# A change to a kernel

A Trainium2 kernel in raw Bass. Each change is traced through the code before it is run; then its result is given, and at the end why.

## The inputs

From the reference program:

~~~python
D_MODEL = 1024
BATCH = 1
SEQ = 256
DEPTH = 2
GRID_W = 64
CTX_LEN = 256
EPS = 1e-6
F32 = jnp.float32
MLA_HEADS = 4
MLA_Q_RANK = 256
MLA_KV_RANK = 128
MLA_NOPE = 64
MLA_ROPE = 32
MLA_V = 64
MLA_QK = MLA_NOPE + MLA_ROPE
Q_BLOCK = 128
ROPE_BASE = 10000.0
HG_HEADS = 4
HG_DK = 64
HG_DV = 64
ML_HEADS = 4
ML_DK = 64
ML_DV = 64
RT_HEADS = 4
RT_DK = 64
RT_DV = 64
CHUNK = 64
N_BRANCH = 4
BRANCH_W = 256
D_FF = 4 * D_MODEL
IN_SIZES = (
    MLA_Q_RANK, MLA_KV_RANK, MLA_ROPE,
    HG_HEADS * HG_DK, HG_HEADS * HG_DV, HG_HEADS * HG_DK, HG_HEADS * HG_DK, HG_HEADS * HG_DV,
    ML_HEADS * ML_DK, ML_HEADS * ML_DK, ML_HEADS * ML_DV, ML_HEADS * ML_DV, 4 * ML_HEADS,
    RT_HEADS * RT_DK, RT_HEADS * RT_DK, RT_HEADS * RT_DV, RT_HEADS * RT_DV,
    N_BRANCH * D_MODEL,
)
IN_WIDTH = sum(IN_SIZES)
kernel_name = 'hybrid_mla_hgrn2_mlstm_retention_dit'
~~~

The reference program's inputs, by name, type and shape:

~~~text
x: float32 [1, 256, 1024]
c: float32 [1, 1024]
ctx: float32 [1, 256, 1024]
c_ctx: float32 [1024]
w_mod: float32 [2, 1024, 6144]
b_mod: float32 [2, 6144]
norm1_g: float32 [2, 1024]
norm2_g: float32 [2, 1024]
w_in: float32 [2, 1024, 7856]
mla_qa_g: float32 [2, 256]
mla_kva_g: float32 [2, 128]
w_uq: float32 [2, 256, 384]
w_ukv: float32 [2, 128, 512]
mla_qn_g: float32 [2, 96]
mla_kn_g: float32 [2, 96]
hg_lb_raw: float32 [2, 256]
hg_norm_g: float32 [2, 64]
ml_gate_b: float32 [2, 16]
ml_norm_g: float32 [2, 64]
rt_decay_logit: float32 [2, 2, 4]
rt_norm_g: float32 [2, 64]
w_branch: float32 [2, 4, 256, 1024]
w_out: float32 [2, 1024, 1024]
w_ff1: float32 [2, 1024, 4096]
w_ff2: float32 [2, 4096, 1024]
~~~

## The kernel

This version passes the check below. Parts that the changes do not touch are left out, as marked.

~~~python
from contextlib import ExitStack
import concourse.bass as bass
from concourse import mybir
ALU = mybir.AluOpType
ACT = mybir.ActivationFunctionType
F32 = mybir.dt.float32
F32R = mybir.dt.float32r
BF16 = mybir.dt.bfloat16
U16 = mybir.dt.uint16
AX_X = mybir.AxisListType.X
P = 128
D = 1024
KD = D // P
LAT = 256
T = 512
DEPTH = 2
HEADS = 4
HD = 64
QK = 96
EPS = 1e-6
LEVELS = [1, 2, 4, 8, 16, 32, 64]
ROTATING = 6
CONSTS = 3
MERGES = [(l, n, m) for l in range(DEPTH) for n in (2 - 1, 2, 3, 0) for m in range(KD)]
SLOTS = 3
SLOT = KD * 256 + 2 * 256
IN_COLS = {
    "ql": (0, 256), "kv": (256, 416),
    "hq": (416, 672), "hv": (672, 928), "hff": (928, 1184), "hfb": (1184, 1440), "hg": (1440, 1696),
    "mq": (1696, 1952), "mk": (1952, 2208), "mv": (2208, 2464), "mo": (2464, 2720), "mg": (2720, 2736),
    "rq": (2736, 2992), "rk": (2992, 3248), "rv": (3248, 3504), "rg": (3504, 3760),
}
GATES0 = 3760
MLA, HG, ML, RT = range(4)
FILL = {
    0: [("hg", 0), ("hg", 1)],
    1: [("mq", 0)], 2: [("mq", 1)], 4: [("mk", 0)], 8: [("mk", 1)],
    16: [("mv", 0), ("mv", 1)], 32: [("mv", 2), ("mv", 3)], 64: [("mo", 0)],
    128: [("mo", 1)],
}
class Signal:
    def __init__(self, sem, reached):
        self.sem, self.reached, self.count, self.events = sem, reached, 0, {}
    def up(self, event):
        self.count += 1
        self.events[event] = self.count
        return self.sem, 1
    def at(self, event):
        if self.reached and event not in self.reached:
            raise KeyError(event)
        return self.sem, self.reached.get(event, 1)
def extra(l, stage, i):
# ... lines 53 to 72 stand in the diff
ML_FILL = (5, 6, 7)
def rt_fill(l, n):
    return (n,) if l == 0 else (2 * n, 2 * n + 1)
PARTED = [("in", n) for n in ("hff", "hfb", "hv", "hg", "mq", "mk", "mv", "mo", "rq", "rk", "rv", "rg")]
PARTED += [("gate", HG, j) for j in range(4)] + [("in", "kv"), ("in", "ql")]
PARTED += [("gate", n, j) for n in (ML, RT, MLA) for j in range(4)] + [("out", b) for b in range(4)]
VALUES = ("hv", "mv", "rv")
FF_STEPS = 4 * KD
def part_key(l, part):
    return (part[0], l) + part[1:]
def part_product(l, part):
    kind, j = part[0], part[-1]
    if kind == "in":
        return j, l, 3 if j in VALUES else 1
    return ("wo", l, 2 * j + 1) if kind == "out" else ("gt", l, part[1], 2 * j + 1)
def before_part(l, part):
    n = PARTED.index(part) - 2
    if n >= 0:
        return part_product(l, PARTED[n])
    return part_product(l - 1, PARTED[n]) if l else None
def next_part(part):
    return PARTED[PARTED.index(part) + 1]
def ff_block(l, f):
    half, i = divmod(f, 2 * KD)
    return ("ff1", l, KD * half + i) if i < KD else ("ff2", l, i - KD, half)
def ff_product(l, f, j=1):
    kind, _, b, *half = ff_block(l, f)
    return ("f1", l, 2 * b + j) if kind == "ff1" else ("f2", l, b, half[0])
def gate_blocks(l, n, js=range(4)):
    return [key for j in js for key in [("gate", l, n, j)] + extra(l, "gate", (n, j))]
def weight_plan():
    plan = []
    for l in range(DEPTH):
        for n in ("hff", "hfb", "hq", "hv", "hg", "mq", "mk", "mv", "mo", "rq", "rk", "rv", "rg"):
            plan += [("in", l, n)] + extra(l, "in", n)
        plan += gate_blocks(l, HG)
        plan += [("in", l, "kv"), ("in", l, "ql")] + gate_blocks(l, ML, [0]) + [("up", l)]
        plan += gate_blocks(l, ML, [1, 2, 3])
        for n in (RT, MLA):
            plan += gate_blocks(l, n)
        plan += [("out", l, b) for b in range(4)]
        plan += [ff_block(l, 0), ff_block(l, 1)]
        for f in range(FF_STEPS):
            plan += ([ff_block(l, f + 2)] if f + 2 < FF_STEPS else []) + extra(l, "ff", f)
    return plan
# ... lines 118 to 135 left out
def build(nc, io, reached):
    with ExitStack() as ctx:
# ... lines 138 to 273 left out
        s_row = signal("modulation_rows")
        s_mod = signal("modulation")
# ... lines 276 to 320 left out
        def sources(key):
            kind, l = key[0], key[1]
            if kind == "mod":
# ... lines 324 to 367 left out
        def _(pe):
# ... lines 369 to 449 left out
            def modulation(key):
                pack = pack_of(key)
                i = key[2] - pack[1]
                w = weights(pe, key)[:, 0:2048].rearrange("p (k c) -> p k c", k=KD)
                ps = bank(("mrow", pack), fixed=1) if i == 0 else PS[ROTATING + 1]
                modulate_rows(ps, w, i, i == 0, key == pack_end(pack)).then_inc(*product.up(key))
                new_last[key] = key
            def modulation_columns(pack):
                n = pack[2]
                pe.wait_ge(*s_row.at(("row", pack)))
                ps = bank(("mcol", pack))
                for j in range(2):
                    last = pe.matmul(ps[:, j * 2 * n:(j + 1) * 2 * n], mrow[:, j * P:(j + 1) * P], tab("sel")[:, 0:2 * n],
                                     start=True, stop=True)
                last.then_inc(*product.up(("mcol", pack)))
# ... lines 465 to 515 left out
            def merge(l, n, ms=range(KD)):
                nt = T if l == 0 else LAT
                last_round = 1 if l == 0 else 0
                for m in ms:
                    j, i = divmod(m, 2)
                    slot = weights(pe, ("gate", l, n, j))
                    wb = slot[:, 2048:2560].rearrange("p (k c) -> p k c", k=2)
                    parted(("gt", l, n, m), l, ("gate", n, j), i, M_HI, M_LO, nt)
                    if m == 0:
                        pe.wait_ge(*s_og.at(("og", n, l, last_round if n == ML else 1)))
                    dense(("br", l, n, m), wb, i * P, OUT[:, n % 2], 2, nt)
                    if i:
                        new_last[("gate", l, n, j)] = ("br", l, n, m)
                    else:
                        for key in extra(l, "gate", (n, j)):
                            modulation(key)
# ... lines 532 to 583 left out
            def hgrn_values(l):
# ... lines 585 to 588 left out
                for j in range(2):
                    ps = bank(("o", HG, l, j), fixed=j)
# ... lines 591 to 605 left out
                    last.then_inc(*product.up(("o", HG, l, j)))
# ... lines 607 to 646 left out
            def mlstm(l):
# ... lines 648 to 654 left out
                for h in range(HEADS):
# ... lines 656 to 663 left out
                    merge(l, HG, HG_FILL[h])
# ... lines 665 to 698 left out
            def retention_values(l, j):
                pe.wait_ge(*s_rv.at(("prob", l, 2 * j + 1, 2 if l == 0 else 1)))
                ps = bank(("o", RT, l, j), fixed=j)
# ... lines 702 to 710 left out
                last.then_inc(*product.up(("o", RT, l, j)))
# ... lines 712 to 792 left out
            def mla_output(l, j, g, n):
                pe.wait_ge(*s_aa.at(("pt", l, 2 * j + 1, g, 1)))
                ps = bank(("o", MLA, l, j), fixed=j) if g == 0 else PS[ROTATING + j]
# ... lines 796 to 818 left out
                w_hi, w_lo = [w.rearrange("p (k c) -> p k c", k=kt) for w in ff_parts(l, f)]
                x_hi, x_lo = (H_HI, H_LO) if kind == "ff1" else (HID_HI, HID_LO)
                for j in range(width // P):
                    key = ff_product(l, f, j)
                    ps = bank(key)
                    c = slice(j * P, (j + 1) * P)
                    for k in range(kt):
                        if j == 0 and k % (kt // 2) == 0:
                            pe.wait_ge(*s_wlo.at((l, f, k // (kt // 2))))
                        if f % (2 * KD) == KD:
                            pe.wait_ge(*s_f2.at(("hid", l, 16 * half[0] + k)))
                        pe.matmul(ps[:, 0:nt], w_hi[:, k, c], x_hi[:, k, 0:nt], start=(k == 0), stop=False)
                        pe.matmul(ps[:, 0:nt], w_hi[:, k, c], x_lo[:, k, 0:nt], start=False, stop=False)
                        last = pe.matmul(ps[:, 0:nt], w_lo[:, k, c], x_hi[:, k, 0:nt], start=False, stop=(k == kt - 1))
                    last.then_inc(*product.up(key))
            def ff_first(l):
                nt = T if l == 0 else LAT
                tiles = [(f, j, bank(ff_product(l, f, j))) for f in range(2) for j in range(2)]
                for k in range(KD):
                    pe.wait_ge(*s_h.at(("h", l, 1, k)))
                    for f, j, ps in tiles:
                        w_hi, w_lo = [w.rearrange("p (k c) -> p k c", k=KD)[:, k, j * P:(j + 1) * P] for w in ff_parts(l, f)]
                        if j == 0 and k % 4 == 0:
                            pe.wait_ge(*s_wlo.at((l, f, k // 4)))
                        pe.matmul(ps[:, 0:nt], w_hi, H_HI[:, k, 0:nt], start=(k == 0), stop=False)
                        pe.matmul(ps[:, 0:nt], w_lo, H_HI[:, k, 0:nt], start=False, stop=False)
                    pe.wait_ge(*s_hl.at(("hl", l, k)))
                    for f, j, ps in tiles:
                        w_hi = ff_parts(l, f)[0].rearrange("p (k c) -> p k c", k=KD)[:, k, j * P:(j + 1) * P]
                        last = pe.matmul(ps[:, 0:nt], w_hi, H_LO[:, k, 0:nt], start=False, stop=(k == KD - 1))
                        if k == KD - 1:
                            last.then_inc(*product.up(ff_product(l, f, j)))
            pe.wait_ge(s_const.sem, 16 * CONSTS)
            for l in range(DEPTH):
                nt = T if l == 0 else LAT
                rounds = range(2 if l == 0 else 1)
                if l == 0:
                    first_rows(0)
                norm_sum(l, 0)
                first_products(l)
                def fill(tiles):
                    for name, j in tiles:
                        proj(l, name, j)
                        if j == (1 if name in VALUES else 0):
                            for key in extra(l, "in", name):
# ... lines 864 to 870 stand in the diff
                for L in LEVELS:
                    hgrn_level(l, L)
                    fill(FILL[L])
                hgrn_cross(l)
                fill(FILL[128])
                gate_products(l)
                fill([("rq", 0), ("rq", 1)])
                gate_columns(l)
                fill([("rk", 0), ("rk", 1)])
                mlstm_rows(l)
                hgrn_values(l)
                if l == 0:
                    modulation_columns(PACKS[0])
                mlstm_turn(l)
                for j in range(2):
                    proj(l, "rg", j)
                    if j == 0:
                        for i in range(2):
                            branch_sum(HG, l, i)
                merge(l, HG, [0, 1])
                mlstm(l)
                for j in range(2):
                    proj(l, "kv", j)
                for j in range(2):
                    proj(l, "ql", j)
                for g in rounds:
# ... lines 897 to 910 stand in the diff
                    mla_values(l, h, g, n)
                    merge(l, RT, rt_fill(l, n))
                    if n + 1 == len(work):
                        mla_spread(l)
                    if h % 2:
                        mla_output(l, h // 2, g, n)
                merge(l, MLA)
                for b in range(4):
                    for j in range(2):
                        parted(("wo", l, 2 * b + j), l, ("out", b), j, A_HI, A_LO, nt,
                               "a" if b + j == 0 else None)
                        if l == 0 and b + j == 0:
                            modulation_columns(PACKS[2])
                    new_last[("out", l, b)] = ("wo", l, 2 * b + 1)
                norm_sum(l, 1)
                ff_first(l)
                for f in range(1, FF_STEPS):
                    if f > 1:
                        ff_multiply(l, f)
                    if f - 1 in FF_PACKS and l == 0:
                        modulation_columns(FF_PACKS[f - 1])
                    for key in extra(l, "ff", f - 1) if f else []:
                        modulation(key)
        @block.sync
        def _(sp):
            def load(n):
                key = plan[n]
                if n >= SLOTS and blocks_last:
                    last = blocks_last[plan[n - SLOTS]]
                    before = plan[n - SLOTS]
                    user = s_wlo if before[0] in ("ff1", "ff2") and last[0] in range(DEPTH) else product
                    sp.wait_ge(*user.at(last))
                base = (n % SLOTS) * SLOT
                for a, b, src in sources(key):
                    sp.dma_start(ring[:, base + a:base + b], src).then_inc(loaded[n % SLOTS].sem, 16)
            sp.dma_start(csv, io["c"]).then_inc(s_const.sem, 16)
            sp.dma_start(par[:, :], io["params"]).then_inc(s_const.sem, 16)
            sp.dma_start(tf[:, :], io["tables"]).then_inc(s_const.sem, 16)
            for i in range(2):
                sp.dma_start(X[:, 4 * i:4 * i + 4], io["x"][:, 4 * i:4 * i + 4]).then_inc(s_input[i].sem, 16)
            def load_first(i):
                for x in range(2):
                    a = (i + FIRST * x) * 2048
                    sp.dma_start(unit(4 * (2 * i + x), 4), io["w_mod"][0, :, a:a + 2048]).then_inc(s_first[2 * i + x].sem, 16)
# ... lines 955 to 962 left out
            for n in range(3, len(plan)):
                load(n)
                if plan[n][0] == "gate" and plan[n][2:] == (HG, 1):
                    l = plan[n][1]
                    sp.wait_ge(*product.at(("o", HG, l, 1)))
# ... lines 968 to 973 left out
                if plan[n][0] == "gate" and plan[n][2:] == (RT, 2):
                    l = plan[n][1]
                    sp.wait_ge(*s_og.at(("og", RT, l, 1)))
# ... lines 977 to 980 left out
                if plan[n][0] == "up":
                    sp.wait_ge(*s_og.at(("og", HG, plan[n][1], 1)))
# ... lines 983 to 987 left out
        def _(act):
# ... lines 989 to 1028 left out
            def first_rows(i):
                ps = read(act, ("mrow", i))
                freed(("mrow", i), "modulation_rows", ("row", i))
# ... lines 1032 to 1035 left out
            def modulation_rows(pack):
                act.wait_ge(*product.at(pack_end(pack)))
                if PACKS.index(pack):
                    act.wait_ge(*product.at(("mcol", PACKS[PACKS.index(pack) - 1])))
                freed(("mrow", pack), "modulation_rows", ("row", pack))
                act.activation(mrow, PS[ROTATING + 1][:, 0:256], ACT.Copy).then_inc(*s_row.up(("row", pack)))
# ... lines 1042 to 1077 left out
            def merged_high(l, ks):
                nt = T if l == 0 else LAT
                for k in ks:
                    act.wait_ge(*s_ma.at(("acc", l, MLA, k)))
# ... lines 1082 to 1145 left out
            def branch_features(n, l):
# ... lines 1147 to 1151 left out
                if n == HG:
                    part_high(l, ("gate", HG, 0))
# ... lines 1154 to 1172 left out
            def merge(l, n, ms=range(KD)):
                nt = T if l == 0 else LAT
                for m in ms:
                    if m % 2 == 0:
                        part_high(l, next_part(("gate", n, m // 2)))
                    ps = read(act, ("gt", l, n, m))
                    freed(("gt", l, n, m), "merge_gate", ("sg", l, n, m))
                    i = MERGES.index((l, n, m))
                    if i >= 3:
                        before = MERGES[i - 3]
                        act.wait_ge(*(s_mv.at(("mp", *before)) if before[1] == HG else s_ma.at(("acc", *before))))
                    act.activation(SG[:, i % 3, 0:nt], ps[:, 0:nt], ACT.Sigmoid).then_inc(*s_sg.up(("sg", l, n, m)))
                    if n == MLA and m >= 2:
                        merged_high(l, [m - 2])
# ... lines 1187 to 1200 left out
            def mlstm(l):
# ... lines 1202 to 1207 left out
                for h in range(HEADS):
# ... lines 1209 to 1212 left out
                    merge(l, HG, HG_FILL[h])
# ... lines 1214 to 1226 left out
            def mla_latents(l):
                nt = T if l == 0 else LAT
                last_round = 1 if l == 0 else 0
                act.wait_ge(*s_og.at(("og", HG, l, 1)))
# ... lines 1231 to 1273 left out
                    for h in range(HEADS):
                        ps = read(act, ("ahs", l, x, h))
                        if x == 0:
                            act.wait_ge(*product.at(("ahs", l, 1, h)))
                        else:
                            act.wait_ge(*s_av.at(("hn", l, 0, h)))
                        freed(("ahs", l, x, h), "mla_scalar", ("hln", l, x, h))
                        act.activation(AP_[h][0:QK, 0:n], ps[0:QK, 0:n], ACT.Ln, bias=tab("eps", QK))\
                            .then_inc(*s_aa.up(("hln", l, x, h)))
                    for h in range(HEADS):
                        r = AP_[h][0:QK, 0:n]
                        act.wait_ge(*s_aa.at(("hln", l, x, h)))
                        act.activation(r, r, ACT.Exp, scale=-0.5).then_inc(*s_aa.up(("hrt", l, x, h)))
                merge(l, ML, [4])
            def mla_exp(l, h, g, n):
                w = T if g == 0 else LAT
                for i in range(2):
                    act.wait_ge(*s_av.at(("nmax", l, h, g, i)))
                    ps = bank_of(("as", l, h, g, i))
                    freed(("as", l, h, g, i), "mla_scalar", ("exp", l, h, g, i))
                    if n >= 2:
                        act.wait_ge(*product.at(("at", l, *work_of(l)[n - 2], i)))
                    c = 2 * (n % 2) + i
                    act.activation(AP_[c][:, 0:w], ps[:, 0:w], ACT.Exp, bias=sm[:, 52 + c:53 + c], scale=QK ** -0.5,
                                   accum_out=asum[:, g, 4 * i + h:4 * i + h + 1]).then_inc(*s_aa.up(("exp", l, h, g, i)))
            def mla_turned(l, h, g, n):
                s0 = 0 if g == 0 else 2
                for i in range(2):
                    ps = read(act, ("at", l, h, g, i))
                    freed(("at", l, h, g, i), "mla_scalar", ("pt", l, h, g, i))
                    if n >= 4:
                        hb, gb = work_of(l)[n - 4]
                        act.wait_ge(*product.at(("ao", l, hb // 2, gb)))
                    act.activation(APT[n % 4][:, s0:4, i * P:(i + 1) * P],
                                   ps[:, :].rearrange("p (s t) -> p s t", s=4)[:, s0:4, :], ACT.Copy)\
                        .then_inc(*s_aa.up(("pt", l, h, g, i)))
            act.wait_ge(s_const.sem, 16 * CONSTS)
            act.wait_ge(*s_mod.at("zero"))
            act.activation(wide[:, :, 14:16], csv, ACT.Silu).then_inc(*s_sil.up("wide"))
            act.wait_ge(*s_mod.at("lbdiff"))
            act.activation(lbt[:, 4:8], lbt[:, 0:4], ACT.Sigmoid).then_inc(*s_sil.up("lb"))
            retention_decays()
            for l in range(DEPTH):
                nt = T if l == 0 else LAT
                norm(l, 0)
# ... lines 1319 to 1325 stand in the diff
                part_high(l, ("in", "hg"))
                mask_zeros(l, 1)
                mask(l, 1)
                mask_zeros(l, 2)
                part_high(l, ("in", "mq"))
                for name, j in FILL[0]:
                    evac(l, name, j)
                for L in LEVELS[1:]:
                    mask(l, L)
                    if L < 64:
                        mask_zeros(l, 2 * L)
                    for name in {2: ("mk",), 4: ("mv",), 16: ("mo",)}.get(L, ()):
                        part_high(l, ("in", name))
                gate_high(l)
                part_high(l, ("in", "rq"))
                for name, j in FILL[64]:
                    evac(l, name, j)
                hgrn_cross(l)
                for name, j in FILL[128]:
                    evac(l, name, j)
                part_high(l, ("in", "rk"))
                gate_rows(l)
                mlstm_gates(l)
                part_high(l, ("in", "rv"))
                if l == 0:
                    modulation_rows(PACKS[0])
                part_high(l, ("in", "rg"))
                branch_features(HG, l)
                for j in range(2):
# ... lines 1355 to 1369 stand in the diff
                for n, (h, g) in enumerate(work):
                    if n + 1 < len(work):
                        mla_exp(l, *work[n + 1], n + 1)
                    mla_turned(l, h, g, n)
                    merge(l, RT, rt_fill(l, n))
                for j in range(2):
                    ps = read(act, ("rb", l, j))
                    freed(("rb", l, j), "branch_raw", ("rb", l, j))
                    act.activation(RS[:, j, 0:nt], ps[:, 0:nt], ACT.Copy).then_inc(*s_oa.up(("rb", l, j)))
                merge(l, MLA)
                if l == 0:
                    modulation_rows(PACKS[2])
                merged_high(l, [KD - 2, KD - 1])
                norm(l, 1)
                split_high(l, 2)
                for f in range(FF_STEPS):
                    first = ff_block(l, f)[0] == "ff1"
                    if first:
                        hidden(l, 2 * ff_block(l, f)[2])
                    m = f - 3 * KD
                    if m > 0 and l + 1 < DEPTH:
                        square(l + 1, 0, m - 1)
                    if 0 < f and f + 2 < FF_STEPS:
                        split_high(l, f + 2)
                    if first:
                        hidden(l, 2 * ff_block(l, f)[2] + 1)
                    if f in FF_PACKS and l == 0:
                        modulation_rows(FF_PACKS[f])
        @block.vector
        def _(dve):
            def norm(l, w):
                n = T if (w == 0 or l == 0) else LAT
                for k in [KD - 1] if l or w else range(1, KD):
                    sum_square(l, w, k)
                if l == 0 and w == 0:
                    for i in range(2):
                        dve.wait_ge(s_input[i].sem, 16)
                    first_modulation(0)
                dve.wait_ge(*s_sq.at(("rt", l, w)))
                raw = NR if w else ACC
                for k in range(KD):
                    if l == 0 and w == 0 and k and k % 2 == 0:
                        first_modulation(k // 2)
                    for s in range(n // LAT):
                        a = slice(s * LAT, (s + 1) * LAT)
# ... lines 1415 to 1478 left out
            def first_modulation(i):
                ps = read(dve, ("mcol", i))
                freed(("mcol", i), "modulation", ("first", i))
# ... lines 1482 to 1491 left out
            def modulation(pack):
                l, b, n = pack
                ps = read(dve, ("mcol", pack))
                freed(("mcol", pack), "modulation", pack)
                m = slice(2 * b, 2 * b + 2 * n)
                dve.tensor_tensor(modv[:, l, m, :].rearrange("p (x j) s -> p j x s", j=2),
                                  ps[:, 0:4 * n].rearrange("p (j x s) -> p j x s", j=2, x=n),
                                  prm(l, "bmod")[:, m].rearrange("p (x j) -> p j x", j=2).unsqueeze(3).broadcast_to([P, 2, n, 2]),
                                  ALU.add).then_inc(*s_mod.up(pack))
                for w, scale in ((0, 4), (1, 16)):
                    if (l or w) and b <= scale < b + n:
                        dve.wait_ge(*s_mod.at(pack))
                        if pack[1] + n < scale + 4:
                            continue
                        dve.scalar_tensor_tensor(out=coefv[:, l, w], in0=modv[:, l, 24 * w + 8:24 * w + 16, :], scalar=1.0,
                                                 in1=prm(l, ("g1", "g2")[w]).unsqueeze(2).broadcast_to([P, KD, 2]),
                                                 op0=ALU.add, op1=ALU.mult).then_inc(*s_mod.up(("coef", l, w)))
                        dve.wait_ge(*s_mod.at(("coef", l, w)))
# ... lines 1510 to 1601 left out
            def branch_features(n, l):
                nt = T if l == 0 else LAT
                gain = prm(l, {HG: "hgn", RT: "rtn"}[n])
                gate, name = {HG: (HGT, "hg"), RT: (RG, "rg")}[n]
# ... lines 1606 to 1611 left out
                if n == HG:
# ... lines 1613 to 1644 left out
            def merge(l, n, ms=range(KD)):
                nt = T if l == 0 else LAT
                for m in ms:
                    if m % 2 == 0:
                        part_low(l, next_part(("gate", n, m // 2)))
                    dve.wait_ge(*s_sg.at(("sg", l, n, m)))
                    ps = read(dve, ("br", l, n, m))
                    freed(("br", l, n, m), "merge_product", ("mp", l, n, m))
                    g = SG[:, MERGES.index((l, n, m)) % 3, 0:nt]
                    dve.tensor_tensor(ACC[:, m, 0:nt] if n == HG else g, ps[:, 0:nt], g, ALU.mult)\
                        .then_inc(*s_mv.up(("mp", l, n, m)))
                    if n == MLA and m >= 2:
                        merged_low(l, [m - 2])
# ... lines 1658 to 1687 left out
            def mlstm_rows(l):
                rows = slice(0, 64)
                dve.wait_ge(*s_ov.at(("on", HG, l, 1)))
# ... lines 1691 to 1707 left out
            def mlstm(l):
                nt = T if l == 0 else LAT
                nb = 6 if l == 0 else 4
                for h in range(HEADS):
# ... lines 1712 to 1731 left out
                    merge(l, HG, HG_FILL[h])
# ... lines 1733 to 1752 left out
                        if h >= 2:
                            dve.wait_ge(*s_lp.at(("add", l, h - 2)))
                        out = LTMP[:, h % 2, 0:n * HD].rearrange("p (s f) -> p s f", f=HD)
                    dve.tensor_tensor(out, o[:, :, 0:HD], t.unsqueeze(2).broadcast_to([P, n, HD]), ALU.mult)\
                        .then_inc(*s_lv.up(("out", l, h, d)))
            def retention_decays():
                for l in range(DEPTH):
                    dve.wait_ge(*s_la.at(("rln", l)))
                    dve.scalar_tensor_tensor(out=sm[:, 8 * l:8 * l + 8], in0=sm[:, 8 * l:8 * l + 8], scalar=0.0,
                                             in1=sm[:, 32 + 8 * l:40 + 8 * l], op0=ALU.min, op1=ALU.subtract)\
                        .then_inc(*s_rv.up(("lgam", l)))
            def retention_turn(l):
                for x, src in enumerate((RQ, RK)):
                    ps = read(dve, ("rr", l, x))
                    freed(("rr", l, x), "retention_vector", ("sin", l, x))
                    dve.wait_ge(s_rtab.sem, 16 * (l + 1))
                    tmp = unit(20).rearrange("p (j t) -> p j t", j=2)
                    v = src[:, :, 0:LAT]
                    dve.tensor_tensor(tmp, ps[:, :].rearrange("p (j t) -> p j t", j=2),
                                      RSIN.unsqueeze(1).broadcast_to([P, 2, LAT]), ALU.mult).then_inc(*s_rv.up(("sin", l, x)))
                    dve.tensor_tensor(v, v, RCOS.unsqueeze(1).broadcast_to([P, 2, LAT]), ALU.mult)\
                        .then_inc(*s_rv.up(("cos", l, x)))
                    dve.wait_ge(*s_rv.at(("cos", l, x)))
                    dve.tensor_tensor(v, v, tmp, ALU.add).then_inc(*s_rv.up(("rot", l, x)))
                    dve.wait_ge(*s_rv.at(("rot", l, x)))
            def retention_probs(l, j):
                for b in range(3 if l == 0 else 2):
                    for h in (2 * j, 2 * j + 1):
                        if b == 0:
                            dve.wait_ge(*s_rp.at(("d", l, h)))
                        ps = read(dve, ("rqk", l, h, b))
                        freed(("rqk", l, h, b), "retention_vector", ("prob", l, h, b))
                        dve.scalar_tensor_tensor(out=RPTS[h][b], in0=ps[:, :], scalar=HD ** -0.5,
                                                 in1=RD[h][:, 512 * (b % 2):512 * (b % 2) + 512],
                                                 op0=ALU.mult, op1=ALU.mult).then_inc(*s_rv.up(("prob", l, h, b)))
            def retention(l):
                merge(l, ML, [5])
                for j in range(2):
                    mla_turn(l, 0, j)
                retention_probs(l, 0)
                merge(l, ML, [6])
                for j in range(2):
                    mla_turn(l, 1, j)
                retention_probs(l, 1)
                merge(l, ML, [7])
# ... lines 1798 to 1803 stand in the diff
                merge(l, ML, [1])
                ps = read(dve, ("kvb", l))
                freed(("kvb", l), "mla_vector", ("kvn", l))
                dve.scalar_tensor_tensor(out=AKV, in0=AKV, scalar=prm(l, "kva"), in1=ps[:, :],
                                         op0=ALU.mult, op1=ALU.mult).then_inc(*s_av.up(("kvn", l)))
                ps = read(dve, ("qlb", l))
                freed(("qlb", l), "mla_vector", ("qln", l))
                for j in range(2):
                    last = dve.scalar_tensor_tensor(out=AQL[:, j, 0:nt], in0=AQL[:, j, 0:nt], scalar=prm(l, "qa")[:, j:j + 1],
                                                    in1=ps[:, 0:nt], op0=ALU.mult, op1=ALU.mult)
                last.then_inc(*s_av.up(("qln", l)))
                for h in range(HEADS):
                    ps = read(dve, ("aq", l, h))
                    freed(("aq", l, h), "mla_vector", ("aqc", l, h))
                    dve.tensor_copy(AQ[0:QK, h, 0:nt], ps[0:QK, 0:nt]).then_inc(*s_av.up(("aqc", l, h)))
                for h in range(HEADS):
                    ps = read(dve, ("ak", l, h))
                    freed(("ak", l, h), "mla_vector", ("akc", l, h))
                    dve.tensor_copy(AK[0:64, h, :], ps[0:64, :]).then_inc(*s_av.up(("akc", l, h)))
                for s in range(4):
                    ps = read(dve, ("av", l, s))
                    freed(("av", l, s), "mla_vector", ("avc", l, s))
                    dve.tensor_copy(AV[:, s, :], ps[:, 0:256]).then_inc(*s_av.up(("avc", l, s)))
            def mla_head_norms(l):
                nt = T if l == 0 else LAT
                merge(l, ML, [2, 3])
                for x in range(2):
                    src = (AQ, AK)[x]
                    n = nt if x == 0 else T
                    for h in range(HEADS):
                        dve.wait_ge(*s_aa.at(("hrt", l, x, h)))
                        dve.scalar_tensor_tensor(out=src[0:QK, h, 0:n], in0=src[0:QK, h, 0:n],
                                                 scalar=prm(l, ("qn", "kn")[x], QK), in1=AP_[h][0:QK, 0:n],
                                                 op0=ALU.mult, op1=ALU.mult).then_inc(*s_av.up(("hn", l, x, h)))
                merge(l, ML, [4])
            def mla_turn(l, x, j):
                src = (AQ, AK)[x]
                ps = read(dve, ("ar", l, x, j))
                freed(("ar", l, x, j), "mla_vector", ("sin", l, x, j))
                dve.wait_ge(s_atab.sem, 16 * (l + 1))
                v = src[0:QK, 2 * j:2 * j + 2, 0:LAT]
                tmp = unit(44)[0:QK].rearrange("p (j t) -> p j t", j=2)
                dve.tensor_tensor(tmp, ps[0:QK, :].rearrange("p (j t) -> p j t", j=2),
                                  ASIN.unsqueeze(1).broadcast_to([QK, 2, LAT]), ALU.mult)\
                    .then_inc(*s_av.up(("sin", l, x, j)))
# ... lines 1849 to 1851 left out
                dve.tensor_tensor(v, v, tmp, ALU.add).then_inc(*s_av.up(("rope", l, x, j)))
                dve.wait_ge(*s_av.at(("rope", l, x, j)))
            def mla_max(l, h, g, n):
                w = T if g == 0 else LAT
                for i in range(2):
                    c = 2 * (n % 2) + i
                    ps = read(dve, ("as", l, h, g, i))
                    dve.tensor_reduce(sm[:, 48 + c:49 + c], ps[:, 0:w], AX_X, ALU.max).then_inc(*s_av.up(("max", l, h, g, i)))
                    dve.wait_ge(*s_av.at(("max", l, h, g, i)))
                    dve.tensor_scalar(sm[:, 52 + c:53 + c], sm[:, 48 + c:49 + c], -(QK ** -0.5), None, ALU.mult)\
                        .then_inc(*s_av.up(("nmax", l, h, g, i)))
            def residual(l, product_key, event):
                nt = T if l == 0 else LAT
                _, _, w, m = event
                ps = read(dve, product_key)
                freed(product_key, "residual", event)
                x = X if w else XR
                for s in range(nt // LAT):
                    a = slice(s * LAT, (s + 1) * LAT)
                    last = dve.scalar_tensor_tensor(out=X[:, m, a], in0=ps[:, a],
                                                    scalar=modv[:, l, 16 + 24 * w + m, s:s + 1], in1=x[:, m, a],
                                                    op0=ALU.mult, op1=ALU.add)
                last.then_inc(*s_x.up(event))
            dve.memset(GP, 0.0)
            dve.memset(lbefore, 0.0)
            dve.memset(FP, 0.0)
            dve.memset(lbt[:, :], 0.0)
            dve.memset(wide, 0.0)
            dve.memset(zero4, 0.0).then_inc(*s_mod.up("zero"))
            dve.wait_ge(s_const.sem, 16 * CONSTS)
            dve.wait_ge(*s_mod.at("zero"))
            dve.tensor_tensor(lbt[:, 0:4], prm(1, "lb"), prm(0, "lb"), ALU.subtract).then_inc(*s_mod.up("lbdiff"))
            for l in range(DEPTH):
                dve.tensor_copy(sm[:, 8 * l:8 * l + 8], prm(l, "dec")).then_inc(*s_rv.up(("deccopy", l)))
            dve.wait_ge(*s_sil.at("lb"))
            dve.tensor_scalar(lbt[:, 8:12], zero4, -1.0, 1.0, ALU.mult, ALU.add)
            dve.tensor_scalar(lbt[:, 12:16], lbt[:, 4:8], -1.0, 1.0, ALU.mult, ALU.add).then_inc(*s_mod.up("oml"))
            dve.wait_ge(*s_mod.at("oml"))
            for l in range(DEPTH):
                nt = T if l == 0 else LAT
                norm(l, 0)
                if l == 0:
                    retention_decays()
                part_low(l, ("in", "hq"))
# ... lines 1896 to 1902 stand in the diff
                hgrn_place(l, 0)
                hgrn_decay0(l)
                part_low(l, ("in", "mq"))
                query_decay(l, 1)
                gate_product(l, 1)
                for L in LEVELS:
                    if L < 64:
                        query_decay(l, 2 * L)
                    key_decay(l, L)
                    if L < 64:
                        gate_product(l, 2 * L)
                    hgrn_place(l, L)
                    for name, j in FILL[L]:
                        evac(l, name, j)
                    for name in {1: ("mk",), 4: ("mv",), 16: ("mo",), 64: ("rq",)}.get(L, ()):
                        part_low(l, ("in", name))
                gate_low(l)
                query_decay(l, 128)
                key_decay(l, 128)
                part_low(l, ("in", "rk"))
                for name, j in (("rq", 0), ("rq", 1), ("mg", 0)):
                    evac(l, name, j)
                mlstm_gates(l)
                part_low(l, ("in", "rv"))
                for j in range(2):
                    evac(l, "rk", j)
                mlstm_columns(l)
                for j in range(4):
                    evac(l, "rv", j)
                part_low(l, ("in", "rg"))
                if l == 0:
                    modulation(PACKS[0])
                branch_features(HG, l)
                mlstm_rows(l)
                merge(l, HG, [0, 1])
                mlstm(l)
                part_low(l, ("in", "ql"))
                branch_tokens(l)
                retention_turn(l)
                mla_latents(l)
                mla_head_norms(l)
                retention(l)
# ... lines 1945 to 1952 stand in the diff
                    else:
                        dve.wait_ge(*s_aa.at(("exp", l, HEADS - 1, g, 1)))
                        dve.reciprocal(asum[:, 0:g + 1], asum[:, 0:g + 1]).then_inc(*s_av.up(("asum", l)))
                    merge(l, RT, rt_fill(l, n))
                for j in range(2):
                    dve.wait_ge(*product.at(("ao", l, j, nt // LAT - 1)))
                    dve.wait_ge(*s_oa.at(("rb", l, j)))
                    freed(("o", MLA, l, j), "branch_gated", ("og", MLA, l, j))
                    dve.tensor_tensor(OUT[:, MLA % 2, j, 0:nt], PS[ROTATING + j][:, 0:nt], RS[:, j, 0:nt], ALU.mult)\
                        .then_inc(*s_og.up(("og", MLA, l, j)))
                merge(l, MLA)
                merged_low(l, [KD - 2, KD - 1])
                for m in range(KD):
                    if m in (0, 2, 4):
                        part_low(l, ("out", 1 + m // 2))
                    if m == 0:
                        dve.wait_ge(s_xr.sem, 16 * (l + 1))
                    residual(l, ("wo", l, m), ("x", l, 0, m))
                    if m > 1:
                        sum_square(l, 1, m - 1)
                    if l == 0 and m == 0:
                        modulation(PACKS[2])
                    if m in (4, 6):
                        split_low(l, m // 2 - 2)
                norm(l, 1)
                split_low(l, 2)
                for f in range(FF_STEPS):
                    kind, _, b, *half = ff_block(l, f)
                    if kind == "ff1":
                        hidden(l, 2 * b)
                    if 0 < f and f + 2 < FF_STEPS:
                        split_low(l, f + 2)
                    if kind == "ff1":
                        hidden(l, 2 * b + 1)
                    else:
                        if f == FF_STEPS - 1 and l + 1 < DEPTH:
                            part_low(l + 1, ("in", "hff"))
                            part_low(l + 1, ("in", "hfb"))
                        if half[0]:
                            dve.wait_ge(*s_x.at(("half", l, 1, b)))
                        residual(l, ("f2", l, b, half[0]), (("half", "x")[half[0]], l, 1, b))
                        if half[0] and b > 1 and l + 1 < DEPTH:
                            sum_square(l + 1, 0, b - 1)
                    if f - 1 in FF_PACKS and l == 0:
                        modulation(FF_PACKS[f - 1])
        @block.gpsimd
        def _(pool):
            def merge(l, n, ms=range(KD)):
                nt = T if l == 0 else LAT
                for m in ms:
                    pool.wait_ge(*s_mv.at(("mp", l, n, m)))
                    before = MERGES[MERGES.index((l, n, m)) - KD]
                    if before[1] != HG:
                        pool.wait_ge(*s_ma.at(("acc", *before)))
                    pool.tensor_tensor(ACC[:, m, 0:nt], ACC[:, m, 0:nt], SG[:, MERGES.index((l, n, m)) % 3, 0:nt], ALU.add)\
                        .then_inc(*s_ma.up(("acc", l, n, m)))
# ... lines 2009 to 2042 left out
            for l in range(DEPTH):
# ... lines 2044 to 2051 left out
                merge(l, RT)
                merge(l, MLA)
# ... lines 2054 to 2180 left out
~~~

## The check

Each version is built for the chip and then run in the instruction-level simulator with its race detector on. The run must end, and the outputs must be finite and agree with the reference within bounds. A version can fail by a data race, a semaphore race, a deadlock, NaN or inf, wrong values, a read of memory that it has not written, or a refusal by the build. The simulator fills memory that was never written with NaN and refuses most reads of bytes that still belong to an earlier tile.

## Change 1, to the kernel above

~~~diff
--- before.py
+++ after.py
@@ -53,20 +53,21 @@
     if l:
         return []
     if stage == "ff":
-        return [("mod", 1, i - i // 4)] if i % 4 != 3 else []
+        j = i - 4 - (i - 4) // 7
+        return [("mod", 0, 20 + i)] if i < 4 else [("mod", 1, j)] if (i - 4) % 7 != 6 else []
     if stage == "in":
         return [("mod", 0, 8 + IN_EXTRA.index(i))] if i in IN_EXTRA else []
     n, j = i
-    return [("mod", 0, {HG: 12, ML: 16, MLA: 20}[n] + j)] if n != RT else []
+    return [("mod", 0, {HG: 12, MLA: 16}[n] + j)] if n in (HG, MLA) else []
 IN_EXTRA = ("hq", "hv", "rq", "rk")
-PACKS = [(0, 8, 4), (0, 12, 8), (0, 20, 4), (1, 0, 8), (1, 8, 8), (1, 16, 8)]
+PACKS = [(0, 8, 4), (0, 12, 4), (0, 16, 4), (0, 20, 4), (1, 0, 8), (1, 8, 8), (1, 16, 8)]
 def pack_of(key):
     _, l, b = key
     return next(p for p in PACKS if p[0] == l and p[1] <= b < p[1] + p[2])
 def pack_end(pack):
     l, b, n = pack
     return "mod", l, b + n - 1
-FF_PACKS = {10: PACKS[3], 21: PACKS[4]}
+FF_PACKS = {3: PACKS[3], 12: PACKS[4], 21: PACKS[5]}
 FIRST = 4
 FIRST_TILES = [(name, j) for name in ("hff", "hfb") for j in range(2)]
 HG_FILL = [(2, 3), (4, 5), (6,), (7,)]
@@ -864,7 +865,7 @@
                                 modulation(key)
                 fill([("hq", 0), ("hq", 1)])
                 if l:
-                    modulation_columns(PACKS[5])
+                    modulation_columns(PACKS[6])
                 fill([("hv", j) for j in range(4)])
                 hgrn_level(l, 0)
                 fill(FILL[0])
@@ -897,14 +898,14 @@
                     branch_turn(ML, l, g)
                 retention_turn(l)
                 merge(l, ML, [0])
+                if l == 0:
+                    modulation_columns(PACKS[1])
                 mla_heads(l)
                 retention(l)
                 work = work_of(l)
                 mla_scores(l, *work[0])
                 for j in range(2):
                     branch_sum(RT, l, j)
-                if l == 0:
-                    modulation_columns(PACKS[1])
                 for n, (h, g) in enumerate(work):
                     if n + 1 < len(work):
                         mla_scores(l, *work[n + 1])
@@ -1319,7 +1320,7 @@
                 part_high(l, ("in", "hq"))
                 part_high(l, ("in", "hv"))
                 if l:
-                    modulation_rows(PACKS[5])
+                    modulation_rows(PACKS[6])
                 for name in ("hff", "hfb", "hq"):
                     for j in range(2):
                         evac(l, name, j)
@@ -1355,15 +1356,14 @@
                     evac(l, "rg", j)
                 merge(l, HG, [0, 1])
                 mlstm(l)
+                if l == 0:
+                    modulation_rows(PACKS[1])
                 part_high(l, ("in", "ql"))
                 branch_tokens(l)
                 part_high(l, ("gate", ML, 0))
                 mla_latents(l)
                 mla_head_norms(l)
-                merge(l, ML, ML_FILL[:2])
-                if l == 0:
-                    modulation_rows(PACKS[1])
-                merge(l, ML, ML_FILL[2:])
+                merge(l, ML, ML_FILL)
                 branch_features(RT, l)
                 work = work_of(l)
                 mla_exp(l, *work[0], 0)
@@ -1798,6 +1798,8 @@
             def mla_latents(l):
                 nt = T if l == 0 else LAT
                 merge(l, ML, [0])
+                if l == 0:
+                    modulation(PACKS[1])
                 dve.wait_ge(*s_aa.at(("kvrt", l)))
                 dve.wait_ge(*s_aa.at(("qlrt", l)))
                 dve.reciprocal(aroot[:, 0:4 + nt // P], aroot[:, 0:4 + nt // P]).then_inc(*s_av.up(("rec", l)))
@@ -1896,7 +1898,7 @@
                 part_low(l, ("in", "hv"))
                 hgrn_gates(l)
                 if l:
-                    modulation(PACKS[5])
+                    modulation(PACKS[6])
                 part_low(l, ("in", "hg"))
                 for j in range(4):
                     evac(l, "hv", j)
@@ -1945,8 +1947,6 @@
                 work = work_of(l)
                 mla_max(l, *work[0], 0)
                 branch_features(RT, l)
-                if l == 0:
-                    modulation(PACKS[1])
                 for n, (h, g) in enumerate(work):
                     if n + 1 < len(work):
                         mla_max(l, *work[n + 1], n + 1)
~~~

### Trace

1. The diff, hunk by hunk.
- `extra`: the "ff" stage now gives `("mod", 0, 20 + i)` for i < 4, then layer 1 blocks `j = i - 4 - (i - 4) // 7`. The ML gate stage gives nothing; MLA gives 16 + j. This changes the weight ring order.
- `PACKS`: seven packs; (0,12,8) splits into (0,12,4) and (0,16,4), and (0,20,4) moves to the feed-forward.
- `FF_PACKS`: `{3: PACKS[3], 12: PACKS[4], 21: PACKS[5]}`.
- TensorE: layer 1 columns use `PACKS[6]`; columns of `PACKS[1]` move to after `merge(l, ML, [0])`.
- ScalarE: rows use `PACKS[6]`; rows of `PACKS[1]` move to after `mlstm(l)`; the ML merges are joined.
- VectorE: `modulation(PACKS[1])` moves into `mla_latents`; `PACKS[6]` replaces `PACKS[5]`.

2. Block numbering in the "ff" stage.
- i = 0..3 gives (0,20)..(0,23).
- i = 4..9 gives layer 1 blocks 0..5, and i = 10 gives none, since (10-4) % 7 is 6.
- i = 11 gives 7 - 1 = 6 and i = 12 gives 8 - 1 = 7.
- i = 13..16 gives 8..11, 17 none, 18..21 gives 12..15.
- i = 22 and 23 give 16 and 17, 24 none, 25..30 gives 18..23, 31 none.
All 24 layer 1 blocks appear once. The last is at i = 30, and TensorE runs `extra(l, "ff", f - 1)` up to f - 1 = 30. No block is lost. The last blocks of the three packs in `FF_PACKS` are at i = 3, 12 and 21, which are exactly its keys.

3. Coefficients. Does `("coef", 0, 1)` still get made? The condition is `b <= 16 < b + n` and not `pack[1] + n < 20`. Pack (0,12,4) covers 12..15 and skips it. Pack (0,16,4) has 16 + 4 = 20, which is not below 20, so the coefficients are written there from chunks 32..39, that pack's own 2*16 to 2*16+7. Chunks 24..31 come from (0,12,4), earlier on VectorE. `modulation(PACKS[2])` runs in the m = 0 trip, before `norm(l, 1)`. Closed.

4. The moved `PACKS[1]` use. Blocks 12..15 are run by TensorE at even m of `merge(l, HG, ...)`: m = 0 before `mlstm`, then m = 2, 4, 6 through `HG_FILL`. All four are issued inside `mlstm(l)` or before it. ScalarE's `modulation_rows(PACKS[1])` after its own `mlstm(l)` waits for `product.at(pack_end(pack))`, block 15, which TensorE has issued by then without needing that row. TensorE then waits `s_row.at(("row", pack))` after ML m = 0, and ML m = 0 on ScalarE lies outside the printed lines (after or before the row). Rows come first in `act` after `mlstm`, and nothing printed makes that row wait for a later product. VectorE reads `("mcol", PACKS[1])` right after its `merge(l, ML, [0])`, the same place as on TensorE. No cycle shows in printed lines.

5. Bank `PS[ROTATING + 1]` for the MLA pack. Blocks 16..19 run in `merge(l, MLA)` at even m, with `bank(("mrow", pack), fixed=1)` at the first. That is the place the old (0,20,4) used, after `mla_output`, and the rows and columns of `PACKS[2]` keep their calls: rows after `merge(l, MLA)`, columns after the first "wo" product. The last block, 19, is issued at m = 6, before the columns wait. Closed.

6. Now `FF_PACKS`. The TensorE loop reads: `for f in range(1, FF_STEPS)`, then `ff_multiply` if f > 1, then
`if f - 1 in FF_PACKS and l == 0: modulation_columns(FF_PACKS[f - 1])`, then
`for key in extra(l, "ff", f - 1) if f else []: modulation(key)`.
So columns stand before the modulations of the same step. Trips in layer 0:
- f = 1: modulation (0,20), which takes the bank.
- f = 2: modulation (0,21).
- f = 3: modulation (0,22).
- f = 4: 3 is in `FF_PACKS`, so `modulation_columns(PACKS[3])` comes first, and only after it modulation (0,23).

7. Does the columns call at f = 4 need block 23? It begins with `pe.wait_ge(*s_row.at(("row", pack)))` for pack (0,20,4). The only printed writer of that event is ScalarE's `modulation_rows(pack)`, whose first line is `act.wait_ge(*product.at(pack_end(pack)))`. `pack_end((0,20,4))` is ("mod", 0, 23). That `product` count is given by `modulate_rows(...).then_inc(*product.up(key))` in `modulation`, on TensorE, after the wait. The `product` counter counts in issue order, so block 23's count comes after every earlier TensorE product and cannot be met by them.

8. Could the wait be met otherwise? `s_row` counts rows: `Signal.at` gives the count recorded for that very event. Rows of `PACKS[0]`, [1], [2] give lower counts. Later rows stand behind this one on ScalarE. The Trainium skill states that each engine has its own instruction stream and that semaphores carry the synchronisation. The wait stands in TensorE's own stream ahead of the matmuls of block 23; the skill describes only LDWEIGHTS being pulled ahead, with matmuls in program order. Nothing lets block 23 produce its increment first.

9. How did the earlier keys avoid this? The old pack (1,0,8) ended at i = 9 (9 - 2 = 7) with key 10, so its last block ran at f = 10 and its columns at f = 11. The next pack ended at i = 20 (20 - 5 = 15) with key 21. Each key was one past the end. The new keys 3, 12 and 21 equal the end; the same knot would recur at f = 13 and f = 22.

10. The other queues confirm the stop. ScalarE at its f = 3 sits in `modulation_rows(PACKS[3])`. TensorE sits at f = 4. VectorE at f = 4 would wait for ("mcol", pack). The loader only waits for slots and cannot release either.

11. Forecast: the weights, coefficients and moved `PACKS[1]` calls hold in the printed lines. The first certain failure, on every schedule, is in layer 0's feed-forward at f = 4: TensorE waits for a row that ScalarE can only write after TensorE's later product of block 23. A deadlock is expected.

Verdict before the run: it deadlocks (chance of passing: 3 in 100).

### Result

The version deadlocked.

~~~text
DeadlockException: Deadlock detected!
simulate(): machine quiescent with 5 timeline(s) still parked — deadlock:
  Core 0: PE waits for ACT, ACT waits for PE.
  Core 0: PE is stuck at I-3614 (EventSemaphore, just before kernel.py:463): modulation_rows (Sem118) is 7 and must be >= 8. ACT I-10952 (Activation, kernel.py:1042) would add 1, but comes 1 instruction after I-10951, where ACT is stuck; 3 more instructions would add to it.
  Core 0: ACT is stuck at I-10951 (EventSemaphore, just before kernel.py:1042): product (Sem100) is 310 and must be >= 312. PE I-3616 (Matmult, kernel.py:463) would add 1, but comes 2 instructions after I-3614, where PE is stuck; 345 more instructions would add to it.
  Core 0: SP is stuck at I-9885 (DMACopy, kernel.py:946): product (Sem100) is 310 and must be >= 312. PE I-3616 (Matmult, kernel.py:463) would add 1, but comes 2 instructions after I-3614, where PE is stuck; 345 more instructions would add to it.
  Core 0: DVE is stuck at I-13267 (EventSemaphore, just before kernel.py:1477): hidden_high (Sem151) is 16 and must be >= 18. ACT I-10955 (Activation, kernel.py:1100) would add 1, but comes 3 instructions after I-10951, where ACT is stuck; 111 more instructions would add to it.
  Core 0: PL is stuck at I-14877 (EventSemaphore, just before kernel.py:2015): hidden_high (Sem151) is 16 and must be >= 17. ACT I-10955 (Activation, kernel.py:1100) would add 1, but comes 3 instructions after I-10951, where ACT is stuck; 111 more instructions would add to it.
~~~

## Trying a fix

Steps 6, 7 and 9 found it. PE's modulation_rows, 7 of 8, lacks the row of `PACKS[3]`; ACT's product, 310 of 312, lacks block 23 (311 being the parked columns). Each key needs its pack's end plus one: 4, 13, 22, with queue order kept as before.

~~~diff
--- before.py
+++ after.py
@@ -68,5 +68,5 @@
     l, b, n = pack
     return "mod", l, b + n - 1
-FF_PACKS = {3: PACKS[3], 12: PACKS[4], 21: PACKS[5]}
+FF_PACKS = {4: PACKS[3], 13: PACKS[4], 22: PACKS[5]}
 FIRST = 4
 FIRST_TILES = [(name, j) for name in ("hff", "hfb") for j in range(2)]
~~~

Blocks (0,23), (1,7) and (1,15) now run on TensorE at f = 4, 13 and 22, and the columns follow at f = 5, 14 and 23, before the next pack's first block. VectorE writes chunks 40 to 47 at f = 5, before the first residual at f = 8 reads them. The remaining risk is a race on `modv` there, or a later fault hidden until now; `hidden` is not printed, but its signals likely order the two. Chance of passing: 88 in 100.

The patched version passed the check.

The run confirms that the cycle is gone and that the check finds no second fault behind it; nothing was run on a chip. The patch cures the fault. It gives up only the trip that the change had chosen for the three packs: rows and columns come one trip later. "Each key needs its pack's end plus one" holds only for the printed order; moving `modulation_columns` behind the `modulation(key)` loop, not run, would break the cycle too. The forecast's "likely" on `hidden` rests on left-out lines.

## Why change 1 failed

The rule comes from the code and the message: a wait must not stand ahead, on its own queue, of the increment it depends on, here by way of ScalarE. Before the change, keys one past each pack's end kept these lines safe. The Trainium skill's architecture page has engines synchronise only through semaphores, so a chip would hang as well (not run).

The trace in hindsight. Steps 6 to 8 decided it. Step 10 errs twice. "VectorE at f = 4 would wait for ("mcol", pack)": the message has DVE at hidden_high, 16 where 18 is needed, so it stops earlier. "The loader only waits for slots": the loader also has `sp.wait_ge(*s_og.at(("og", RT, l, 1)))` and its like. SP's stop is likely a slot wait, for the slot of block 23. PL, also parked, goes unnamed there. Step 4 leaned partly on left-out lines, as it says; the run got past the moved `PACKS[1]` calls, and the patched version keeps them.

To carry over. When work is renumbered, check each table of trip numbers against the order inside the consuming loop: where the consumer's wait precedes the producer in a trip, its trip must lie past the last producing trip.
